# A change to a kernel

A Trainium2 kernel in Tile for eight cores. Each change is traced through the code before it is run; then its result is given, and at the end why.

## The inputs

From the reference program:

~~~python
D_MODEL = 1024
BATCH = 1
SEQ = 512
DEPTH = 2
CHUNK = 64
POOL_WIDTH = D_MODEL // 2
POOL_WINDOWS = (2, 4, 8, 16)
N_POOL_GROUPS = len(POOL_WINDOWS)
POOL_GROUP = POOL_WIDTH // N_POOL_GROUPS
SB_WIDTH = D_MODEL - POOL_WIDTH
SB_HEAD_DIM = 64
SB_HEADS = SB_WIDTH // SB_HEAD_DIM
Q_BLOCK = 128
IN_WIDTH = POOL_WIDTH + 3 * SB_WIDTH
D_FF = 2816
N_EXPERTS = 8
TOP_K = 2
EXPERT_FF = 2816
MOE_BLOCK = 256
N_DENSE = (DEPTH + 1) // 2
N_MOE = DEPTH // 2
DN_ALPHA = (2 * DEPTH) ** 0.25
DN_BETA = (8 * DEPTH) ** -0.25
LN_EPS = 1e-5
kernel_name = "hymba_pool_stickbreak_deepnorm_moe"
_drawn_inputs = setup_float32
def setup_float32(seed: int = 0) -> dict:
    key = jax.random.key(0)
    ks = jax.random.split(key, 24)
    f32 = jnp.float32
    nrm = lambda k, shape, s: jax.random.normal(k, shape, f32) * s
    x = jax.random.normal(ks[0], (BATCH, SEQ, D_MODEL), f32)
    ln_in_g = 1.0 + nrm(ks[1], (D_MODEL,), 0.02)
    ln_in_b = nrm(ks[2], (D_MODEL,), 0.02)
    w_in = nrm(ks[3], (DEPTH, D_MODEL, IN_WIDTH), D_MODEL ** -0.5)
    w_in = w_in.at[:, :, POOL_WIDTH + 2 * SB_WIDTH:].multiply(DN_BETA)
    pool_w = nrm(ks[4], (DEPTH, N_POOL_GROUPS, POOL_GROUP, POOL_GROUP), POOL_GROUP ** -0.5)
    pool_scale = 1.0 + nrm(ks[5], (DEPTH, POOL_WIDTH), 0.1)
    w_out = nrm(ks[6], (DEPTH, D_MODEL, D_MODEL), D_MODEL ** -0.5) * DN_BETA
    ln1_g = 1.0 + nrm(ks[7], (DEPTH, D_MODEL), 0.02)
    ln1_b = nrm(ks[8], (DEPTH, D_MODEL), 0.02)
    ffn_wg = nrm(ks[9], (N_DENSE, D_MODEL, D_FF), D_MODEL ** -0.5)
    ffn_wu = nrm(ks[10], (N_DENSE, D_MODEL, D_FF), D_MODEL ** -0.5)
    ffn_wd = nrm(ks[11], (N_DENSE, D_FF, D_MODEL), D_FF ** -0.5) * DN_BETA
    moe_router = nrm(ks[12], (N_MOE, D_MODEL, N_EXPERTS), D_MODEL ** -0.5)
    moe_wg = nrm(ks[13], (N_MOE, N_EXPERTS, D_MODEL, EXPERT_FF), D_MODEL ** -0.5)
    moe_wu = nrm(ks[14], (N_MOE, N_EXPERTS, D_MODEL, EXPERT_FF), D_MODEL ** -0.5)
    moe_wd = nrm(ks[15], (N_MOE, N_EXPERTS, EXPERT_FF, D_MODEL), EXPERT_FF ** -0.5) * DN_BETA
    ln2_g = 1.0 + nrm(ks[16], (DEPTH, D_MODEL), 0.02)
    ln2_b = nrm(ks[17], (DEPTH, D_MODEL), 0.02)
    return {"x": x, "ln_in_g": ln_in_g, "ln_in_b": ln_in_b, "w_in": w_in, "pool_w": pool_w,
            "pool_scale": pool_scale, "w_out": w_out, "ln1_g": ln1_g, "ln1_b": ln1_b,
            "ffn_wg": ffn_wg, "ffn_wu": ffn_wu, "ffn_wd": ffn_wd, "moe_router": moe_router,
            "moe_wg": moe_wg, "moe_wu": moe_wu, "moe_wd": moe_wd, "ln2_g": ln2_g, "ln2_b": ln2_b}
def setup_float32(seed=0):
    import zlib
    import numpy as np
    out = dict(_drawn_inputs(seed))
    spreads = {}
    factors = {}
    for name, (base, spread) in spreads.items():
        noise = np.random.default_rng([zlib.crc32(name.encode()), seed]).standard_normal(out[name].shape)
        drawn = base * np.exp(spread * noise) if base else spread * noise
        out[name] = __import__('jax').numpy.asarray(drawn.astype(out[name].dtype))
    for name, factor in factors.items():
        out[name] = (out[name] * factor).astype(out[name].dtype)
    return out
def setup_inputs():
    return {k: jnp.asarray(v).astype(jnp.bfloat16) for k, v in setup_float32(0).items()}
~~~

## The kernel

This version passes the check below. Parts that the changes do not touch are left out, as marked.

~~~python
import math
import contextlib
import numpy as np
import ml_dtypes
from concourse import mybir
import concourse.bass as bass
BF = mybir.dt.bfloat16
F32 = mybir.dt.float32
ACT = mybir.ActivationFunctionType
OP = mybir.AluOpType
AX = mybir.AxisListType
G = [list(range(8))]
SHARD = ("core_a", "core_b", "hbm")
ALPHA = math.sqrt(2.0)
EPS = 1e-5
C = 160
CAP = 160
NEG = -1.0e30
# ... lines 19 to 31 left out
def shared_consts():
    i = np.arange(128)
    ident = np.eye(128)
    negm = np.where(i[:, None] >= i[None, :], NEG, 0.0)
    negu = np.where(i[:, None] >= i[None, :], -1.0, 0.0)
    negones = -np.ones((128, 128))
    ones = np.ones((128, 128))
    ustrict = np.where(i[:, None] < i[None, :], 1.0, 0.0)
    slots = np.arange(C) + 1
    iota = np.broadcast_to(slots, (128, C))
    rep = np.concatenate([np.arange(128)] + [np.arange(128, C)] * 4) + 1
    iota2 = np.broadcast_to(rep, (128, rep.size))
# ... lines 44 to 50 stand in the diff
    for c in range(8):
        w = 2 ** (c // 2 + 1)
        d = i[None, :] - i[:, None]
        band = ((d >= 0) & (d < w)).astype(np.float64)
        cnt = np.minimum(i + 1, w)[None, :]
        b0 = band / cnt - np.eye(128)
# ... lines 57 to 69 stand in the diff
    V, S, P, T, SY = nc.vector, nc.scalar, nc.gpsimd, nc.tensor, nc.sync
    with contextlib.ExitStack() as es:
        cst = es.enter_context(tc.sbuf_pool(name="cst", bufs=1))
        sml = es.enter_context(tc.sbuf_pool(name="sml", bufs=1))
        exA = es.enter_context(tc.sbuf_pool(name="exA", bufs=3))
        wkes = contextlib.ExitStack()
        wk = wkes.enter_context(tc.sbuf_pool(name="wk", bufs=2))
        aes = contextlib.ExitStack()
        ap_ = aes.enter_context(tc.sbuf_pool(name="early", bufs=1, side="right"))
        exB = aes.enter_context(tc.sbuf_pool(name="exB", bufs=4, side="right"))
        ps = es.enter_context(tc.psum_pool(name="ps", bufs=7))
        pid = nc.partition_id()
        def bank(shape=(128, 512), dt=F32):
            return ps.tile(list(shape), dt, name="bank", tag="bank")
        def e8(shape, nm):
            return exA.tile(list(shape), BF, name=nm, tag="e8")
        def g8(shape, nm):
            return exB.tile(list(shape), BF, name=nm, tag="g8")
        def after(inst, on, sync=True):
# ... lines 89 to 92 left out
        sc_d = nc.inline_tensor(sc_np, name="shc")
        cc_d = nc.inline_tensor(cc_np, name="crc")
        NSC, NCC = sc_np.shape[1], cc_np.shape[2]
        xs = wk.tile([64, 1024], BF, name="xs", tag="b2", bufs=1)
        SY.dma_start(out=xs[:], in_=ins["x"][0])
# ... lines 98 to 100 left out
        S.dma_start(out=vrows[0:8, :], in_=rows(ins["ln_in_g"][:]))
        S.dma_start(out=vrows[8:16, :], in_=rows(ins["ln_in_b"][:]))
        shc = cst.tile([128, NSC], BF, name="shc")
        SY.dma_start(out=shc[:, 0:768], in_=sc_d[:, 0:768])
        ident = shc[:, 0:128]
        negm = shc[:, 128:256]
        negu = shc[:, 256:384]
        negones = shc[:, 384:512]
        ones = shc[:, 512:640]
        ustrict = shc[:, 640:768]
        iota = shc[:, 768:768 + C]
# ... lines 112 to 117 stand in the diff
            wqk.append(ap_.tile([128, 8, 128], BF, name=f"wqk{l}"))
            wuv.append(ap_.tile([128, 8, 128], BF, name=f"wuv{l}"))
        def load_win(l, on=None):
            a, b = wqk[l], wuv[l]
            for dst, c in ((a[:, :, 0:64], 512), (a[:, :, 64:128], 1024), (b[:, :, 0:64], 0), (b[:, :, 64:128], 1536)):
                i = SY.dma_start(out=dst, in_=w_in_v[l, :, :, bass.ds(pid * 64 + c, 64)])
                if on is not None:
                    after(i, on)
        load_win(0)
        crc = cst.tile([128, NCC], BF, name="crc")
        SY.dma_start(out=crc[:], in_=cc_d[bass.ds(pid, 1), :, :].rearrange("o p f -> p (o f)"))
# ... lines 129 to 136 stand in the diff
        wg0 = ap_.tile([128, 8, 352], BF, name="wg0")
        wu0 = ap_.tile([128, 8, 352], BF, name="wu0")
        wd0 = ap_.tile([128, 3, 8, 128], BF, name="wd0")
        rt = ap_.tile([128, 8, 8], BF, name="rt")
        wd_v = ins["ffn_wd"][0].rearrange("(r f) c -> f r c", r=8)
        MT = [(0, 128), (128, 128), (256, 96)]
        def load(on, dst, src):
            after(SY.dma_start(out=dst, in_=src), on)
        def load_wout(on, l):
            po = ap_.tile([128, 4, 128], BF, name=f"po{l}")
# ... lines 147 to 161 left out
        def load_late(on):
            load_win(1, on)
            for m, (o, n) in enumerate(MT):
# ... lines 165 to 169 left out
        for half in range(2):
            for k in range(8):
                chunks.append((wg, "moe_wg", k, half))
                if k < 5:
                    chunks.append((wu, "moe_wu", k, half))
        def load_expert(n, on):
            for _ in range(n):
                if not chunks:
                    return
                w, nm, k, half = chunks.pop(0)
                sl = slice(half * 1408, (half + 1) * 1408)
                i = SY.dma_start(out=w[k][:, sl], in_=ins[nm][0, 0, k * 128:(k + 1) * 128, sl])
# ... lines 182 to 185 left out
        S.preload_act_table_set("softplus")
        nh = cst.tile([128, 4], F32, name="nh")
        P.memset(nh[:], -0.5)
# ... lines 189 to 192 left out
        def warm(n, w=512):
            for _ in range(n):
                T.matmul(wbank[:, 0:w], lhsT=wz[:, 0:128], rhs=wz[:, 0:w], start=True, stop=True)
        VI = {"in_g": 0, "in_b": 1, "l1g0": 2, "l1g1": 3, "l1b0": 4, "l1b1": 5, "l2g0": 6, "l2b0": 7}
# ... lines 197 to 201 left out
        def vectors():
            b = bank((128, 72), BF)
            T.transpose(b[:], vrows[:], ident[0:72, 0:72])
            V.tensor_copy(vT[:], b[:])
            V.tensor_copy(vTf[:], vT[:])
            V.tensor_copy(vown[:], vTf[:, 0:64].rearrange("p (v k) -> p v k", k=8)[:, :, bass.ds(pid, 1)].rearrange("p v o -> p (v o)"))
            V.tensor_scalar(vowna[:], vown[:], ALPHA, None, OP.mult)
        def vcol(nm, k, f=False):
            c = VI[nm] * 8 + k
            return (vTf if f else vT)[:, c:c + 1]
        def send(cc, i, dst, src):
            inc = cc.remote_dma_broadcast_einops(dst, src, remote_sem=cc.sems[i], repeat="R p f -> S p R f")
            cc.wait_inc(cc.sems[i], inc, acquire=[dst])
            return cc.last_trigger
        def fold_pool_a(l):
            po, pp = stage[l]
            b = bank((128, 4, 128), BF)
            for g in range(4):
                T.transpose(b[:, g, :], pp[:, g, :], ident)
            ppT = wk.tile([128, 4, 128], BF, name="ppT", tag="ppT", bufs=1)
            for g in range(4):
                S.activation(ppT[:, g, :], b[:, g, :], ACT.Copy, scale=vTf[:, 64 + l * 4 + g:65 + l * 4 + g])
            return ppT
        def fold_pool_b(l, ppT):
            po, pp = stage[l]
            for q in range(2):
                b = bank((64, 4, 128))
# ... lines 229 to 231 left out
                (S.copy if l else V.tensor_copy)(weff[l][0:64, 4 * q:4 * q + 4, 0:128], b[:])
        def gb_cols(nm, gn, bn):
            t = cst.tile([128, 8, 2], BF, name=nm)
# ... lines 235 to 237 left out
        def corr_cols(ws, gbc, n):
            tiles = [(i, min(o, n - 128)) for i in range(len(ws)) for o in range(0, n, 128)]
            b = bank((128, len(tiles), 2))
            for q, (i, o) in enumerate(tiles):
                for k in range(8):
                    T.matmul(b[:, q, :], lhsT=ws[i][:, k, o:o + 128], rhs=gbc[:, k, :], start=(q == 0 and k == 0), stop=(k == 7), skip_group_check=True)
# ... lines 244 to 246 left out
        def corr_rows(nm, nw, n, col, tiles):
            c = cst.tile([2, nw, n], BF, name=f"cr{nm}")
            for i in range(nw):
                b = bank((2, n))
                for q, (j, o) in enumerate(tiles):
                    if j == i:
                        T.matmul(b[:, o:o + 128], lhsT=col[:, q, :], rhs=ident, start=True, stop=True)
                S.copy(c[:, i, :], b[:])
            corr[nm] = c
        def stats_of(r, cc, i, dst):
            sq = wk.tile([128, 256], BF, name="sq")
            V.tensor_tensor(sq[:], r, r, OP.mult)
            b = bank((128, 2, 2))
            for u in range(2):
                for j, s_ in enumerate((r, sq[:])):
                    T.matmul(b[:, u, j:j + 1], lhsT=s_[:, u * 128:(u + 1) * 128], rhs=ones[:, 0:1], start=True, stop=True)
            so = wk.tile([128, 4], F32, name="so")
            V.tensor_scalar(so[:], b[:].rearrange("p u j -> p (u j)"), 1.0 / 1024, None, OP.mult)
            return send(cc, i, dst, so[:])
        class Stats:
            def cols(self, sta, nm):
                s4 = wk.tile([128, 2, 2], F32, name="s4")
                V.tensor_reduce(s4[:].rearrange("p u j -> p (u j)"), sta.rearrange("p s f -> p f s"), AX.X, OP.add)
                c = wk.tile([128, 2], F32, name="c5")
                mu, var = s4[:, :, 0], c[:]
                V.tensor_tensor(var, mu, mu, OP.mult)
                V.scalar_tensor_tensor(var, s4[:, :, 1], EPS, var, OP.add, OP.subtract)
                V.tensor_scalar(var, var, EPS, None, OP.max)
                rsk = sml.tile([128, 2], F32, name=f"rsk{nm}")
                P.tensor_tensor(rsk[:], var, nh[:, 0:2], OP.pow)
                rw = wk.tile([128, 2, 5], BF, name="rw")
                V.tensor_copy(rw[:, :, 0], mu)
                V.tensor_tensor(rw[:, :, 1], var, rsk[:], OP.mult)
                V.tensor_copy(rw[:, :, 2], rsk[:])
                V.tensor_tensor(rw[:, :, 3], rsk[:], rw[:, :, 2], OP.subtract)
                V.tensor_tensor(rw[:, :, 4], mu, rsk[:], OP.mult)
                self.rs, self.rw, self.nm = rsk, rw, nm
                return self
            def rows_(self):
                b = bank((5, 256))
                for u in range(2):
                    T.matmul(b[:, u * 128:(u + 1) * 128], lhsT=self.rw[:, u, :], rhs=ident, start=True, stop=True)
                self.rows = sml.tile([5, 256], BF, name=f"rows{self.nm}")
                V.tensor_copy(self.rows[:], b[:])
            def rep_(self):
                b = bank((128, 2, 256))
                T.matmul(b[:, 0, :], lhsT=selrs, rhs=self.rows[:], start=True, stop=True)
                T.matmul(b[:, 1, :], lhsT=selmm, rhs=self.rows[:], start=True, stop=True)
                self.rep = wk.tile([128, 2, 256], F32, name="rep", bufs=2)
                S.copy(self.rep[:], b[:])
        def own_normed(r, st, gi, bi):
            t1 = wk.tile([128, 256], F32, name="t1", bufs=1)
            h = wk.tile([128, 256], BF, name="hown", bufs=2)
            V.tensor_tensor(t1[:], r, st.rep[:, 0, :], OP.mult)
            V.tensor_tensor(t1[:], t1[:], st.rep[:, 1, :], OP.subtract)
            V.tensor_scalar(h[:], t1[:], vowna[:, VI[gi]:VI[gi] + 1], vowna[:, VI[bi]:VI[bi] + 1], OP.mult, OP.add)
            return h
        class Mixer:
# ... lines 305 to 327 left out
            def qk_out(self, h):
                hs, b = slice(h * 256, (h + 1) * 256), self.bq[h]
                if self.l == 1:
                    st = self.st[h]
# ... lines 332 to 348 left out
            def uv_out(self, h):
                b = self.bu[h]
                if self.l == 1:
                    st = self.st[h]
# ... lines 353 to 383 left out
                at = wk.tile([128, 512], BF, name="at", bufs=2)
# ... lines 385 to 394 left out
            def pool(self):
# ... lines 396 to 402 left out
                inc = self.cc.remote_dma_broadcast_einops(dst, src, remote_sem=self.cc.sems[0], repeat="R p h f -> S p h R f")
                self.cc.wait_inc(self.cc.sems[0], inc, acquire=[dst])
# ... lines 405 to 409 left out
        with tc.collective(replica_groups=G, shared_outs=[xT[:], ya[:], ra[:], sta[0][:], sta[1][:]], sems=9) as cc:
            warm(WARM[0])
            stt = wk.tile([64, 2, 6], F32, name="stt", bufs=1)
            mv = wk.tile([64, 2], F32, name="mv", bufs=1)
            ve = wk.tile([64, 1], F32, name="ve", bufs=1)
            rs = wk.tile([64, 1], F32, name="rs", bufs=1)
# ... lines 416 to 424 left out
            V.tensor_scalar(xs[:], xs[:], mv[:, 0:1], rs[:], OP.subtract, OP.mult)
            xo = wk.tile([128, 8, 64], BF, name="xo", tag="ppT", bufs=1)
            for q in range(2):
                b = bank((128, 4, 64), BF)
                for i in range(4):
                    k = 4 * q + i
                    T.transpose(b[:, i, :], xs[:, k * 128:(k + 1) * 128], ident[0:64, 0:64])
                for i in range(4):
                    k = 4 * q + i
                    if i % 2 == 0:
                        S.activation(xo[:, k, :], b[:, i, :], ACT.Identity, bias=vT0[:, 8 + k:9 + k], scale=vT0[:, k:k + 1])
                    else:
                        V.tensor_scalar(xo[:, k, :], b[:, i, :], vT0[:, k:k + 1], vT0[:, 8 + k:9 + k], OP.mult, OP.add)
                trx = send(cc, 7 + q, xT[:, :, 4 * q:4 * q + 4, :].rearrange("p r k t -> p r (k t)"), xo[:, 4 * q:4 * q + 4, :].rearrange("p k t -> p (k t)"))
            load_early(trx)
            warm(WARM[1])
            mx = Mixer(0, xT, None, cc, ya)
# ... lines 442 to 462 left out
            S.preload_act_table_set("silu_and_others")
            ppT = fold_pool_a(0)
            def own_x(h):
                return xT[:, 4 * h:4 * h + 4, bass.ds(pid, 1), :].rearrange("p r o t -> p (r o) t")
            pre = []
            for h in range(2):
                q = wk.tile([128, 256], BF, name="pre")
                V.tensor_scalar(q[:].rearrange("p (r t) -> p r t", r=4), own_x(h), vowna[:, 2:3], None, OP.mult)
                pre.append(q)
# ... lines 472 to 476 left out
            for h in range(2):
                b = bank((128, 256))
                for r in range(8):
                    T.matmul(b[:], lhsT=weff[0][:, r, 0:128], rhs=ya[:, h, r, :], start=(r == 0), stop=(r == 7))
                wob.append(b)
            for h in range(2):
                b = wob[h]
                rg_ = wk.tile([128, 256], BF, name="rsc")
                V.scalar_tensor_tensor(rg_[:], b[:], vown[:, 2:3], pre[h][:], OP.mult, OP.add)
                send(cc, 3 + 2 * h, ra[:, h], rg_[:])
                V.scalar_tensor_tensor(r0[h][:].rearrange("p (r t) -> p r t", r=4), own_x(h), ALPHA, b[:].rearrange("p (r t) -> p r t", r=4), OP.mult, OP.add)
                trst = stats_of(r0[h][:], cc, 4 + 2 * h, sta[h][:])
# ... lines 489 to 494 left out
        with tc.collective(replica_groups=G, shared_outs=[gt[0][:], gt[1][:], gt[2][:], rb_[:], stb[0][:], stb[1][:]], sems=10) as cc:
            lst = [Stats(), Stats()]
            bs = {}
            def ffn_mm(h, m, i):
                o, n = MT[m]
                if i == 0:
                    bs[h, m] = bank((128, 2, 256))
                b = bs[h, m]
                for k in range(8):
                    T.matmul(b[0:n, i, :], lhsT=(wg0, wu0)[i][:, k, o:o + n], rhs=ra[:, h, k, :], start=(k == 0 and i == 0), stop=False, skip_group_check=True)
            tgs = {}
            def ffn_corr(h, m):
                o, n = MT[m]
                b = bs[h, m]
                for i in range(2):
                    T.matmul(b[0:n, i, :], lhsT=corr["gu"][:, i, o:o + n], rhs=lst[h].rows[0:2, :], start=False, stop=True, skip_group_check=True)
                tg = tgs[h, m] = wk.tile([128, 2, 256], BF, name="tg")
                V.tensor_tensor(tg[0:n], b[0:n], lst[h].rep[0:n, 0:1, :].broadcast_to([n, 2, 256]), OP.mult)
                sg = wk.tile([128, 256], BF, name="sg")
                S.activation(sg[0:n, :], tg[0:n, 0, :], ACT.Silu)
                return sg
            def ffn_out(h, m, sg):
                o, n = MT[m]
                G_ = wk.tile([128, 256], BF, name="G")
                V.tensor_tensor(G_[0:n, :], sg[0:n, :], tgs[h, m][0:n, 1, :], OP.mult)
                return send(cc, 3 * h + m, gt[m][0:n, h], G_[0:n, :])
# ... lines 521 to 550 left out
            S.preload_act_table_set("softplus")
            hg, hown, wdb = [], [], []
            for h in range(2):
                hown.append(own_normed(r0[h][:], lst[h], "l1g0", "l1b0"))
                q = wk.tile([128, 256], BF, name="pre")
                V.tensor_scalar(q[:], hown[h][:], vown[:, 6:7], None, OP.mult)
                hg.append(q)
            wdb = {}
            def down(h, m):
                o, n = MT[m]
                if m == 0:
                    wdb[h] = bank((128, 256))
                for r in range(8):
                    T.matmul(wdb[h][:], lhsT=wd0[0:n, m, r, :], rhs=gt[m][0:n, h, r, :], start=(m == 0 and r == 0), stop=(m == 2 and r == 7))
            def down_out(h):
                rg_ = wk.tile([128, 256], BF, name="rsc")
                V.scalar_tensor_tensor(rg_[:], wdb[h][:], vown[:, 6:7], hg[h][:], OP.mult, OP.add)
                send(cc, 6 + 2 * h, rb_[:, h], rg_[:])
                V.tensor_tensor(r1[h][:], wdb[h][:], hown[h][:], OP.add)
# ... lines 570 to 574 left out
            stats_of(r1[0][:], cc, 7, stb[0][:])
            down(1, 2)
            down_out(1)
            trst = stats_of(r1[1][:], cc, 9, stb[1][:])
            c2 = corr_cols((wqk[1], wuv[1]), gb2, 128)
            ppT = fold_pool_a(1)
            corr_rows("qkuv", 2, 128, *c2)
            fold_pool_b(1, ppT)
        rg = ap_.tile([128, 8, 8], BF, name="rg")
        rbt = ap_.tile([128, 8, 8], BF, name="rbt")
        gbR = cst.tile([128, 2, 8], F32, name="gbR")
        idR = cst.tile([128, 137], BF, name="idR")
        wTs = {}
        def router_a():
# ... lines 589 to 595 stand in the diff
                b = bank((128, 8))
# ... lines 597 to 602 stand in the diff
                b = bank((128, 4, 128), BF)
                for r in range(4):
                    T.transpose(b[:, r, :], weff[1][:, 4 * q + r, 0:128], ident)
                S.copy(wT[:, 4 * q:4 * q + 4, :], b[:])
            return wT
        def ext_b(wT):
            b = bank((128, 8, 16))
            for r in range(8):
                T.matmul(b[:, r, 0:9], lhsT=wT[:, r, :], rhs=idR[:, 128:137], start=True, stop=True)
            S.copy(weff[1][:, :, 128:137], b[:, :, 0:9])
        ya = e8((128, 2, 8, 256), "ya")
        rM = e8((128, 2, 8, 256), "rM")
        stM = [sml.tile([128, 8, 20], F32, name=f"stM{h}", bufs=1) for h in range(2)]
        lst = [Stats(), Stats()]
        with tc.collective(replica_groups=G, shared_outs=[ya[:], rM[:], stM[0][:], stM[1][:]], sems=7) as cc:
            mx = Mixer(1, rb_, lst, cc, ya)
            lst[0].cols(stb[0][:], "b0")
# ... lines 620 to 626 left out
            lst[1].cols(stb[1][:], "b1")
            mx.scores(0, 0)
            lst[1].rows_()
            mx.uv_out(0)
            router_a()
            wT = ext_a()
            lst[1].rep_()
            load_expert(10, f1)
            mx.qk_out(1)
            mx.uv_out(1)
# ... lines 637 to 645 stand in the diff
            mx.expo(0, 0)
            mx.y_out(0)
            mx.expo(1, 0)
            mx.expo(1, 1)
            mx.y_out(1)
            S.preload_act_table_set("silu_and_others")
            hown.append(own_normed(r1[1][:], lst[1], "l2g0", "l2b0"))
            wob = []
            for h in range(2):
                b = bank((128, 2, 137))
                for u in range(2):
                    T.matmul(b[:, u, :], lhsT=hown[h][:, u * 128:(u + 1) * 128], rhs=idR[:], start=(u == 0), stop=False, skip_group_check=True)
                wob.append(b)
            for h in range(2):
                b = wob[h]
                for u in range(2):
                    for r in range(8):
                        T.matmul(b[:, u, :], lhsT=ya[:, h, r, u * 128:(u + 1) * 128], rhs=weff[1][:, r, :], start=False, stop=(r == 7), skip_group_check=True)
# ... lines 664 to 667 left out
                for u in range(2):
                    S.activation(junk[:], b[:, u, 0:128], ACT.Square, accum_out=sto[:, u, 9:10])
                V.tensor_copy(sto[:, :, 0:9], b[:, :, 128:137])
                send(cc, 3 + 2 * h, rM[:, h], rtm[:].rearrange("p t f -> p (t f)"))
                trm = send(cc, 4 + 2 * h, stM[h][:], sto[:].rearrange("p t f -> p (t f)"))
# ... lines 673 to 677 left out
        gb = late.tile([64, 4, 1024], BF, name="gb")
        for i, nm in enumerate(("ln1_g", "ln1_b", "ln2_g", "ln2_b")):
            after(SY.dma_start(out=gb[:, i, :], in_=ins[nm][1:2, :].broadcast_to([64, 1024])), trm)
        load_expert(32, trm)
        wd = [late.tile([128, 2, 1024], BF, name=f"wd_{k}") for k in range(11)]
        for k in range(11):
            i = SY.dma_start(out=wd[k][:], in_=ins["moe_wd"][0, 0, k * 256:(k + 1) * 256, :].rearrange("(j p) d -> p j d", p=128))
            after(i, trm)
        st = sml.tile([128, 4, 10], F32, name="st", bufs=1)
        for h in range(2):
# ... lines 688 to 726 stand in the diff
        gate = mo.tile([128, 4], F32, name="gate", bufs=1)
        S.activation(gate[:], d2[:], ACT.Tanh, scale=0.5)
        pos = mo.tile([128, 4], F32, name="pos", bufs=1)
        V.scalar_tensor_tensor(pos[:], b[:], 1.0, mb[:], OP.add, OP.mult)
# ... lines 731 to 764 stand in the diff
                for k in range(8):
                    T.matmul(b[:, i, :], lhsT=wt[k][:, j * 128:(j + 1) * 128], rhs=hs[:, k, :], start=(k == 0), stop=(k == 7))
# ... lines 767 to 785 stand in the diff
            P2 = mo.tile([128, 4, C], BF, name="P2", tag="Pm", bufs=1)
            G2 = mo.tile([128, 4, 256], BF, name="G2", tag="Pg", bufs=1)
            for t in range(4):
                V.tensor_scalar(P2[:, t, 0:128], iota[:, 0:128], p2[:, t:t + 1], None, OP.is_equal)
                V.tensor_scalar(G2[:, t, 0:128], iota[:, 0:128], p2[:, t:t + 1], gate[:, t:t + 1], OP.is_equal, OP.mult)
            T2 = mo.tile([128, 8, C], BF, name="T2", tag="hs", bufs=1)
            b = bank((128, 4, 128), BF)
            for t in range(4):
                T.transpose(b[:, t, :], G2[:, t, 0:128], ident)
            V.tensor_copy(T2[:, 0:4, 0:128].rearrange("q t (s p) -> q s t p", p=16), b[:].rearrange("q a b -> q (a b)").rearrange("q (s t p) -> q s t p", s=8, t=4))
            A = e8((128, 32, 128), "ovA")
            for k in range(8):
                b = bank((128, 128))
                for t in range(4):
                    T.matmul(b[:], lhsT=xh[:, t, k * 128:(k + 1) * 128], rhs=P2[:, t, 0:128], start=(t == 0), stop=(t == 3))
                V.tensor_scalar(A[:, 22 + k, :], b[:], vcol("l1g1", k, True), vcol("l1b1", k, True), OP.mult, OP.add)
            for j in range(22):
                b = bank((128, 2, 128))
                for i, wt in enumerate((wg, wu)):
                    for k in range(8):
                        T.matmul(b[:, i, :], lhsT=wt[k][:, j * 128:(j + 1) * 128], rhs=A[:, 22 + k, :], start=(k == 0), stop=(k == 7))
                sg = mo.tile([128, C], BF, name="sge", bufs=3)
                S.activation(sg[:, 0:128], b[:, 0, :], ACT.Silu)
                V.tensor_tensor(A[:, j, :], b[:, 1, :], sg[:, 0:128], OP.mult)
            for h in range(2):
                sl = slice(h * 512, (h + 1) * 512)
                b = bank()
                for j in range(22):
                    T.matmul(b[:], lhsT=A[:, j, :], rhs=wd[j // 2][:, j % 2, sl], start=(j == 0), stop=(j == 21))
                y2 = mo.tile([128, 2, 512], BF, name="y2", tag="ysb", bufs=2)
                S.copy(y2[:, 0, :], b[:])
                s2 = mo.tile([128, 4, 512], BF, name="s2", tag="sc", bufs=1)
                for t in range(4):
                    b = bank()
                    T.matmul(b[:], lhsT=T2[:, t, 0:128], rhs=y2[:, 0, :], start=True, stop=True)
                    V.tensor_copy(s2[:, t, :], b[:])
                r2 = e8((64, 8, 512), "ovr")
                with tc.collective(replica_groups=G, shared_outs=[r2[:]], sems=1) as cc:
                    inc = cc.remote_dma_broadcast_einops(r2[:], s2[:], remote_sem=cc.sems[0], rearrange="R (S p) t d -> S (t p) R d", sizes={"p": 16})
                    cc.wait_inc(cc.sems[0], inc, acquire=[r2[:]])
                b = bank((64, 512))
                for r in range(8):
# ... lines 828 to 898 stand in the diff
            for blk in range(-(-(512 - CAP) // 128)):
                overflow(blk)
            rest()
~~~

## The check

Each version is built for the chip and then run in the instruction-level simulator with its race detector on. The run must end, and the outputs must be finite and agree with the reference within bounds. A version can fail by a data race, a semaphore race, a deadlock, NaN or inf, wrong values, a read of memory that it has not written, or a refusal by the build. The simulator fills memory that was never written with NaN and refuses most reads of bytes that still belong to an earlier tile. Tile gives a tile its slot at its first write; tiles of one tag take their slots in the order in which the code first writes them, while other ready work may be reordered; a deadlock over slots is found when the kernel is built.

## Change 1, to the kernel above

~~~diff
--- before.py
+++ after.py
@@ -44,7 +44,11 @@
     rep = np.zeros((128, 256))
     rep[2:4, 0:128] = 1.0
     rep[4, 128:256] = 1.0
-    return np.concatenate([ident, negm, negu, negones, ones, ustrict, iota, iota2, rep], axis=1).astype(bf16)
+    rsel = np.zeros((128, 4, 64))
+    for q in range(128):
+        for t in range(4):
+            rsel[q, t, t * 16 + q % 16] = 1.0
+    return np.concatenate([ident, negm, negu, negones, ones, ustrict, iota, iota2, rep, rsel.reshape(128, 256)], axis=1).astype(bf16)
 def core_consts():
     i = np.arange(128)
     out = []
@@ -57,13 +61,9 @@
         b1 = band / w - np.eye(128)
         d2 = d + 128
         boff = ((d2 >= 0) & (d2 < w)).astype(np.float64) / w
-        sel = np.zeros((128, 4, 64))
-        for q in range(64):
-            tok = 64 * c + q
-            sel[tok % 128, tok // 128, q] = 1.0
-        oneh = np.zeros((128, 8))
-        oneh[:, c] = 1.0
-        out.append(np.concatenate([b0, b1, boff, sel.reshape(128, 256), oneh], axis=1))
+        sel = np.zeros((128, 64))
+        sel[(64 * c + np.arange(64)) % 128, np.arange(64)] = 1.0
+        out.append(np.concatenate([b0, b1, boff, sel], axis=1))
     return np.stack(out).astype(bf16)
 def kernel(tc, ins, outs):
     nc = tc.nc
@@ -112,6 +112,7 @@
         iota2 = shc[:, 768 + C:768 + C + 256]
         selrs = shc[0:5, 1024 + C:1152 + C]
         selmm = shc[0:5, 1152 + C:1280 + C]
+        rsel = shc[:, 1280 + C:1536 + C].rearrange("p (t m) -> p t m", t=4)
         w_in_v = ins["w_in"].rearrange("l (k p) c -> l p k c", p=128)
         wqk, wuv = [], []
         for l in range(2):
@@ -129,8 +130,7 @@
         band0 = crc[:, 0:128]
         band1 = crc[:, 128:256]
         bandx = crc[:, 256:384]
-        sel = crc[:, 384:640].rearrange("p (t q) -> p t q", t=4)
-        oneh = crc[:, 640:648]
+        sel = crc[:, 384:448]
         SY.dma_start(out=shc[:, 768:NSC], in_=sc_d[:, 768:NSC])
         weff = [ap_.tile([128, 8, 137], BF, name=f"weff{l}") for l in range(2)]
         stage = {}
@@ -589,7 +589,6 @@
             V.tensor_tensor(rg[:], rt[:], vT[:, 24:32].unsqueeze(2).broadcast_to([128, 8, 8]), OP.mult)
             V.tensor_tensor(rbt[:], rt[:], vT[:, 40:48].unsqueeze(2).broadcast_to([128, 8, 8]), OP.mult)
             V.tensor_copy(idR[:, 0:128], ident)
-            V.tensor_copy(idR[:, 128:136], rg[:, bass.ds(pid, 1), :].rearrange("p o e -> p (o e)"))
             V.memset(idR[:, 136:137], 1.0)
         def router_b():
             for i, src in enumerate((rg, rbt)):
@@ -597,6 +596,7 @@
                 for k in range(8):
                     T.matmul(b[:], lhsT=ones, rhs=src[:, k, :], start=(k == 0), stop=(k == 7))
                 V.tensor_copy(gbR[:, i, :], b[:])
+            V.scalar_tensor_tensor(idR[:, 128:136], gbR[:, 0, :], -1.0 / 1024, rg[:, bass.ds(pid, 1), :].rearrange("p o e -> p (o e)"), OP.mult, OP.add)
         def ext_a():
             wT = wk.tile([128, 8, 128], BF, name="wT", tag="b2", bufs=1)
             for q in range(2):
@@ -637,9 +637,9 @@
             mx.suffix(0, 0)
             mx.scores(1, 0)
             mx.scores(1, 1)
+            router_b()
             ext_b(wT)
             mx.pool()
-            router_b()
             hown = [own_normed(r1[0][:], lst[0], "l2g0", "l2b0")]
             mx.suffix(1, 0)
             mx.suffix(1, 1)
@@ -688,39 +688,33 @@
             V.tensor_reduce(st[:, 2 * h:2 * h + 2, :].rearrange("p t f -> p (t f)"), stM[h][:].rearrange("p s f -> p f s"), AX.X, OP.add)
         wkes.close()
         mo = es.enter_context(tc.sbuf_pool(name="mo", bufs=1, reuse_waits="tile"))
-        mu = mo.tile([128, 4], F32, name="mu4", bufs=1)
-        V.tensor_scalar(mu[:], st[:, :, 8], 1.0 / 1024, None, OP.mult)
         va = mo.tile([128, 4], F32, name="va4", bufs=1)
-        V.tensor_tensor(va[:], mu[:], mu[:], OP.mult)
-        V.scalar_tensor_tensor(va[:], st[:, :, 9], 1.0 / 1024, va[:], OP.mult, OP.subtract)
+        V.scalar_tensor_tensor(va[:], st[:, :, 8], -1.0 / 1024 ** 2, st[:, :, 8], OP.mult, OP.mult)
+        V.scalar_tensor_tensor(va[:], st[:, :, 9], 1.0 / 1024, va[:], OP.mult, OP.add)
         V.tensor_scalar(va[:], va[:], 0.0, EPS, OP.max, OP.add)
         rs = mo.tile([128, 4], F32, name="rs4", bufs=1)
         P.tensor_tensor(rs[:], va[:], nh[:], OP.pow)
-        nmr = mo.tile([128, 4], F32, name="nmr", bufs=1)
-        V.scalar_tensor_tensor(nmr[:], mu[:], -1.0, rs[:], OP.mult, OP.mult)
-        xh = e8((128, 4, 1024), "xh")
-        for t in range(4):
-            S.activation(xh[:, t, :].rearrange("p (s c) -> p s c", s=8), rM[:, t // 2, :, (t % 2) * 128:(t % 2 + 1) * 128], ACT.Identity, bias=nmr[:, t:t + 1], scale=rs[:, t:t + 1])
+        mu = mo.tile([128, 4], F32, name="mu4", bufs=1)
+        V.tensor_scalar(mu[:], st[:, :, 8], 1.0 / 1024, None, OP.mult)
+        nmu = mo.tile([128, 4], BF, name="nmu", bufs=1)
+        V.tensor_scalar(nmu[:], st[:, :, 8], -1.0 / 1024, None, OP.mult)
         lg = mo.tile([128, 4, 8], F32, name="lg", bufs=1)
-        tm = mo.tile([128, 4, 8], F32, name="tm", bufs=1)
         def bt(ap):
             return ap.unsqueeze(2).broadcast_to([128, 4, 8])
-        def be(ap):
-            return ap.unsqueeze(1).broadcast_to([128, 4, 8])
-        V.tensor_tensor(tm[:], bt(mu[:]), be(gbR[:, 0, :]), OP.mult)
-        V.tensor_tensor(lg[:], st[:, :, 0:8], tm[:], OP.subtract)
-        V.tensor_tensor(lg[:], lg[:], bt(rs[:]), OP.mult)
-        V.tensor_tensor(lg[:], lg[:], be(gbR[:, 1, :]), OP.add)
+        for t in range(4):
+            V.scalar_tensor_tensor(lg[:, t, :], st[:, t, 0:8], rs[:, t:t + 1], gbR[:, 1, :], OP.mult, OP.add)
         m8 = mo.tile([128, 4, 8], F32, name="m8", bufs=1)
         for t in range(4):
             V.max(m8[:, t, :], lg[:, t, :])
         lo = lg[:, :, bass.ds(pid, 1)].rearrange("p t o -> p (t o)")
         mb = mo.tile([128, 4], BF, name="mb2", bufs=1)
         V.tensor_tensor(mb[:], lo, m8[:, :, 1], OP.is_ge)
+        warm(18)
         b = bank((128, 4))
         T.matmul(b[:], lhsT=ustrict, rhs=mb[:], start=True, stop=False, skip_group_check=True)
         for t in range(3):
             T.matmul(b[:, t + 1:4], lhsT=ones, rhs=mb[:, t:t + 1].broadcast_to([128, 3 - t]), start=False, stop=(t == 2), skip_group_check=True)
+        warm(4)
         d2 = mo.tile([128, 4], F32, name="d2", bufs=1)
         V.tensor_tensor(d2[:], m8[:, :, 1], m8[:, :, 0], OP.add)
         V.scalar_tensor_tensor(d2[:], lo, 2.0, d2[:], OP.mult, OP.subtract)
@@ -731,34 +725,65 @@
         Pm = mo.tile([128, 4, C], BF, name="Pm", tag="Pm", bufs=1)
         Pg = mo.tile([128, 4, 256], BF, name="Pg", tag="Pg", bufs=1)
         for t in range(4):
-            V.tensor_scalar(Pm[:, t, :], iota, pos[:, t:t + 1], None, OP.is_equal)
+            V.tensor_scalar(Pm[:, t, :], iota, pos[:, t:t + 1], rs[:, t:t + 1], OP.is_equal, OP.mult)
+        mrow = mo.tile([1, C], BF, name="mrow", bufs=1)
+        hs = mo.tile([128, 8, C], BF, name="hs", tag="hs", bufs=1)
+        def raw(k, t):
+            return rM[:, t // 2, k, (t % 2) * 128:(t % 2 + 1) * 128]
+        hb = [bank((128, 3, C)) for _ in range(3)]
+        for t in range(4):
+            for k in range(3):
+                T.matmul(hb[0][:, k, :], lhsT=raw(k, t), rhs=Pm[:, t, :], start=(k == 0 and t == 0), stop=False, skip_group_check=True)
+        b = bank((1, C))
+        for t in range(4):
+            T.matmul(b[:], lhsT=nmu[:, t:t + 1], rhs=Pm[:, t, :], start=(t == 0), stop=(t == 3))
+        V.tensor_copy(mrow[:], b[:])
+        for k in range(8):
+            o = hb[k // 3][:, k % 3, :]
+            if k >= 3:
+                for t in range(4):
+                    T.matmul(o, lhsT=raw(k, t), rhs=Pm[:, t, :], start=(k % 3 == 0 and t == 0), stop=False, skip_group_check=True)
+            if k in (5, 7):
+                for q in ((0, 1, 2, 3, 4, 5) if k == 5 else (6, 7)):
+                    T.matmul(hb[q // 3][:, q % 3, :], lhsT=ones[0:1, :], rhs=mrow[:], start=False, stop=True, skip_group_check=True)
+                    if q // 3 == 1:
+                        S.activation(hs[:, q, :], hb[q // 3][:, q % 3, :], ACT.Identity, bias=vcol("l1b1", q, True), scale=vcol("l1g1", q, True))
+                    else:
+                        V.tensor_scalar(hs[:, q, :], hb[q // 3][:, q % 3, :], vcol("l1g1", q, True), vcol("l1b1", q, True), OP.mult, OP.add)
+        GE = mo.tile([128, 22, C], BF, name="GE", tag="GE", bufs=1)
+        xh = e8((128, 4, 1024), "xh")
+        hx = mo.tile([128, 2, 512], BF, name="hx", tag="ysb", bufs=2)
         hr = mo.tile([64, 1024], BF, name="hr", bufs=1)
-        hrb = []
-        for h in range(2):
-            b = bank((64, 512))
+        nmr = mo.tile([128, 4], F32, name="nmr", bufs=1)
+        PT = mo.tile([128, 2, 4, 128], BF, name="PT", bufs=1)
+        need = mo.tile([1, 1], mybir.dt.int32, name="need", bufs=1)
+        def slots_needed():
+            mk = mo.tile([128, 4, 8], BF, name="mk", bufs=1)
+            V.tensor_tensor(mk[:], lg[:], bt(m8[:, :, 1]), OP.is_ge)
+            b = bank((1, 8))
             for t in range(4):
-                T.matmul(b[:], lhsT=sel[:, t, :], rhs=xh[:, t, h * 512:(h + 1) * 512], start=(t == 0), stop=(t == 3))
-            hrb.append(b)
-        hs = mo.tile([128, 8, C], BF, name="hs", tag="hs", bufs=1)
-        for k in range(8):
-            b = bank((128, C))
+                T.matmul(b[:], lhsT=ones[:, 0:1], rhs=mk[:, t, :], start=(t == 0), stop=(t == 3))
+            V.tensor_reduce(need[:], b[:], AX.X, OP.max)
+        def gate_matrix():
+            V.tensor_scalar(gate[:], gate[:], 0.5, 0.5, OP.mult, OP.add)
+            V.scalar_tensor_tensor(nmr[:], mu[:], -1.0, rs[:], OP.mult, OP.mult)
             for t in range(4):
-                T.matmul(b[:], lhsT=xh[:, t, k * 128:(k + 1) * 128], rhs=Pm[:, t, :], start=(t == 0), stop=(t == 3))
-            if k % 2 == 0:
-                S.activation(hs[:, k, :], b[:], ACT.Identity, bias=vcol("l1b1", k, True), scale=vcol("l1g1", k, True))
-            else:
-                V.tensor_scalar(hs[:, k, :], b[:], vcol("l1g1", k, True), vcol("l1b1", k, True), OP.mult, OP.add)
-        mk = mo.tile([128, 4, 8], BF, name="mk", bufs=1)
-        V.tensor_tensor(mk[:], lg[:], bt(m8[:, :, 1]), OP.is_ge)
-        b = bank((1, 8))
-        for t in range(4):
-            T.matmul(b[:], lhsT=ones[:, 0:1], rhs=mk[:, t, :], start=(t == 0), stop=(t == 3))
-        need = mo.tile([1, 1], mybir.dt.int32, name="need", bufs=1)
-        V.tensor_reduce(need[:], b[:], AX.X, OP.max)
-        V.tensor_scalar(gate[:], gate[:], 0.5, 0.5, OP.mult, OP.add)
-        for t in range(4):
-            V.tensor_scalar(Pg[:, t, :], iota2, pos[:, t:t + 1], gate[:, t:t + 1], OP.is_equal, OP.mult)
-        GE = mo.tile([128, 22, C], BF, name="GE", bufs=1)
+                V.tensor_scalar(Pg[:, t, :], iota2, pos[:, t:t + 1], gate[:, t:t + 1], OP.is_equal, OP.mult)
+        def normed(t, o):
+            S.activation(xh[:, t, o * 512:(o + 1) * 512].rearrange("p (s c) -> p s c", s=4), rM[:, t // 2, 4 * o:4 * o + 4, (t % 2) * 128:(t % 2 + 1) * 128], ACT.Identity, bias=nmr[:, t:t + 1], scale=rs[:, t:t + 1])
+        def residual():
+            V.tensor_copy(hx[:].rearrange("p c d -> p (c d)"), xh[:, bass.ds(pid // 2, 1), :].rearrange("p o d -> p (o d)"))
+            for o in range(0, 1024, 512):
+                b = bank((64, 512))
+                T.matmul(b[:], lhsT=sel, rhs=hx[:, o // 512, :], start=True, stop=True)
+                V.tensor_tensor(hr[:, o:o + 512], b[:], gb[:, 0, o:o + 512], OP.mult)
+            V.tensor_tensor(hr[:], hr[:], gb[:, 1, :], OP.add)
+            V.tensor_scalar(hr[:], hr[:], ALPHA, None, OP.mult)
+        def gate_matrix_t(k):
+            b = bank((128, 512), BF)
+            for t in range(4):
+                T.transpose(b[:, t * 128:(t + 1) * 128], Pg[:, t, k * 128:(k + 1) * 128], ident)
+            V.tensor_copy(PT[:, k].rearrange("q t (s p) -> q s t p", p=16), b[:].rearrange("q (s t p) -> q s t p", s=8, t=4))
         for j in range(22):
             b = bank((128, 2, C))
             for i, wt in enumerate((wg, wu)):
@@ -767,19 +792,18 @@
             sg = mo.tile([128, C], BF, name="sge", bufs=3)
             S.activation(sg[:], b[:, 0, :], ACT.Silu)
             V.tensor_tensor(GE[:, j, :], b[:, 1, :], sg[:], OP.mult)
-            if j == 8:
+            if j == 0:
+                gate_matrix()
+            if j == 1:
+                slots_needed()
+            if 2 <= j < 10:
+                normed((j - 2) // 2, j % 2)
+            if j == 11:
                 many = nc.values_load(need[0:1, 0:1], min_val=0, max_val=512)
-        for h in range(2):
-            tmp = mo.tile([64, 512], BF, name="tmpr")
-            V.tensor_tensor(tmp[:], hrb[h][:], gb[:, 0, h * 512:(h + 1) * 512], OP.mult)
-            V.tensor_tensor(tmp[:], tmp[:], gb[:, 1, h * 512:(h + 1) * 512], OP.add)
-            V.tensor_scalar(hr[:, h * 512:(h + 1) * 512], tmp[:], ALPHA, None, OP.mult)
-        PT = mo.tile([128, 2, 4, 128], BF, name="PT", bufs=1)
-        for k in range(2):
-            b = bank((128, 512), BF)
-            for t in range(4):
-                T.transpose(b[:, t * 128:(t + 1) * 128], Pg[:, t, k * 128:(k + 1) * 128], ident)
-            V.tensor_copy(PT[:, k].rearrange("q t (s p) -> q s t p", p=16), b[:].rearrange("q (s t p) -> q s t p", s=8, t=4))
+            if j in (12, 13):
+                gate_matrix_t(j - 12)
+            if j == 15:
+                residual()
         def overflow(blk):
             p2 = mo.tile([128, 4], F32, name="p2", tag="pos2", bufs=1)
             V.tensor_scalar(p2[:], pos[:], float(-(CAP + 128 * blk)), None, OP.add)
@@ -828,71 +852,105 @@
                     T.matmul(b[:], lhsT=ident[0:64, 0:64], rhs=r2[:, r, :], start=(r == 0), stop=(r == 7))
                 V.tensor_tensor(hr[:, sl], hr[:, sl], b[:], OP.add)
         def rest():
-            stt = mo.tile([64, 2, 6], F32, name="sttf", bufs=1)
-            ys, rcs, fin_b = {}, {}, []
-            def down0(h):
-                b = ys[h, 0] = bank()
-                for j in range(22):
-                    T.matmul(b[:], lhsT=GE[:, j, 0:128], rhs=wd[j // 2][:, j % 2, h * 512:(h + 1) * 512], start=(j == 0), stop=(j == 21))
+            pieces = [(0, 512), (512, 256), (768, 256)]
+            stt = mo.tile([64, 3, 6], F32, name="sttf", bufs=1)
+            rc = e8((128, 4, 1024), "rc")
+            rcs = [rc[:].rearrange("p t d -> p (t d)")[:, 4 * o:4 * (o + n)].rearrange("p (t d) -> p t d", t=4) for o, n in pieces]
+            fa = e8((128, 8, 512), "fa")
+            fas = [fa[0:64]] + [fa[64:128].rearrange("p r d -> p (r d)")[:, 2048 * q:2048 * (q + 1)].rearrange("p (r d) -> p r d", r=8) for q in range(2)]
+            fin = mo.tile([64, 1024], BF, name="fin", bufs=1)
+            ysb = [mo.tile([128, 2, 512], BF, name="ysb", tag="ysb", bufs=2) for _ in range(2)]
+            y0, fb, fg, scs = {}, {}, {}, {}
+            fgt = mo.tile([128, 8, C], BF, name="fgt", tag="hs", bufs=1)
+            def down0(q, lo=0, hi=22):
+                o, n = pieces[q]
+                if lo == 0:
+                    y0[q] = bank((128, n))
+                for j in range(lo, hi):
+                    T.matmul(y0[q][:], lhsT=GE[:, j, 0:128], rhs=wd[j // 2][:, j % 2, o:o + n], start=(j == 0), stop=(j == 21))
             def down1(h):
-                b = ys[h, 1] = bank()
+                b = bank()
                 for j in range(22):
                     q = j % 4
                     T.matmul(b[32 * q:32 * q + 32, :], lhsT=GE[:, j, 128:C], rhs=wd[j // 2][:, j % 2, h * 512:(h + 1) * 512], start=(j < 4), stop=(j >= 18), skip_group_check=True)
-            def y_copy(h):
-                ysb = ys[h] = mo.tile([128, 2, 512], BF, name="ysb", tag="ysb", bufs=2)
-                V.tensor_copy(ysb[:, 0, :], ys[h, 0][:])
-                S.copy(ysb[:, 1, :], ys[h, 1][:])
-            def scatter(cc, h):
-                sc = mo.tile([128, 4, 512], BF, name="sc", tag="sc", bufs=1)
+                S.copy(ysb[h][:, 1, :], b[:])
+            def y_copy(q):
+                o, n = pieces[q]
+                V.tensor_copy(ysb[o // 512][:, 0, o % 512:o % 512 + n], y0[q][:])
+            def scatter(cc, q):
+                o, n = pieces[q]
+                h, p = o // 512, o % 512
+                if q < 2:
+                    scs[0] = mo.tile([128, 4, 512], BF, name="sc", tag="sc", bufs=1)
+                sc = scs[0] if q == 0 else scs[0][:].rearrange("p (a t) d -> p a (t d)", a=2)[:, q - 1].rearrange("p (t d) -> p t d", t=4)
+                per = 512 // n
+                for g in range(4 // per):
+                    b = bank((128, per, n))
+                    for k in (1, 0):
+                        for i in range(per):
+                            T.matmul(b[:, i, :], lhsT=PT[:, k, g * per + i, :], rhs=ysb[h][:, k, p:p + n], start=(k == 1 and i == 0), stop=(k == 0), skip_group_check=True)
+                    if g % 2 == 0:
+                        S.copy(sc[:, g * per:(g + 1) * per, :], b[:])
+                    else:
+                        V.tensor_copy(sc[:, g * per:(g + 1) * per, :], b[:])
+                inc = cc.remote_dma_broadcast_einops(rcs[q], sc[:] if q == 0 else sc, remote_sem=cc.sems[q], rearrange="R (S p) t d -> S (R p) t d", sizes={"p": 16})
+                cc.wait_inc(cc.sems[q], inc, acquire=[rcs[q]])
+            def total(q):
+                o, n = pieces[q]
+                f = fb[q] = bank((64, n))
+                T.matmul(f[:], lhsT=ident[0:64, 0:64], rhs=hr[:, o:o + n], start=True, stop=False)
                 for t in range(4):
-                    b = bank()
-                    for k in range(2):
-                        T.matmul(b[:], lhsT=PT[:, k, t, :], rhs=ys[h][:, k, :], start=(k == 0), stop=(k == 1))
-                    if t % 2 == 0:
-                        S.copy(sc[:, t, :], b[:])
+                    T.matmul(f[:], lhsT=rsel[:, t, :], rhs=rcs[q][:, t, :], start=False, stop=(t == 3))
+                V.bn_stats(stt[:, q, :], f[:])
+                if q < 2:
+                    times_g(q)
+            def times_g(q):
+                o, n = pieces[q]
+                fg[q] = fgt[0:64].rearrange("p k c -> p (k c)")[:, o:o + n]
+                V.tensor_tensor(fg[q], fb[q][:], gb[:, 2, o:o + n], OP.mult)
+            with tc.collective(replica_groups=G, shared_outs=[rc[:], fa[:]], sems=6) as cc:
+                down0(0)
+                y_copy(0)
+                down1(0)
+                down1(1)
+                scatter(cc, 0)
+                down0(1)
+                y_copy(1)
+                down0(2, 0, 11)
+                scatter(cc, 1)
+                down0(2, 11, 22)
+                y_copy(2)
+                scatter(cc, 2)
+                total(0)
+                total(1)
+                warm(6)
+                total(2)
+                mv = mo.tile([64, 2], F32, name="mvf", bufs=1)
+                V.bn_aggr(mv[:], stt[:].rearrange("p a b -> p (a b)"))
+                ve = mo.tile([64, 1], F32, name="vef", bufs=1)
+                V.tensor_scalar(ve[:], mv[:, 1:2], EPS, None, OP.add)
+                rsf = mo.tile([64, 1], F32, name="rsf", bufs=1)
+                P.tensor_tensor(rsf[:], ve[:], nh[0:64, 0:1], OP.pow)
+                times_g(2)
+                nm = mo.tile([64, 1], F32, name="nmf", bufs=1)
+                V.scalar_tensor_tensor(nm[:], mv[:, 0:1], -1.0, rsf[:], OP.mult, OP.mult)
+                vb = mo.tile([128, 4, 256], BF, name="vb", tag="Pg", bufs=1)
+                vb = vb[0:64].rearrange("p t d -> p (t d)")
+                for q, (o, n) in enumerate(pieces):
+                    sl = slice(o, o + n)
+                    if q == 0:
+                        V.tensor_scalar(vb[:, sl], gb[:, 2, sl], nm[:], None, OP.mult)
                     else:
-                        V.tensor_copy(sc[:, t, :], b[:])
-                inc = cc.remote_dma_broadcast_einops(rcs[h][:], sc[:], remote_sem=cc.sems[h], rearrange="R (S p) t d -> S (t p) R d", sizes={"p": 16})
-                cc.wait_inc(cc.sems[h], inc, acquire=[rcs[h][:]])
-            def gather_sum(h):
-                f = bank((64, 512))
-                T.matmul(f[:], lhsT=ident[0:64, 0:64], rhs=hr[:, h * 512:(h + 1) * 512], start=True, stop=False)
-                for r in range(8):
-                    T.matmul(f[:], lhsT=ident[0:64, 0:64], rhs=rcs[h][:, r, :], start=False, stop=(r == 7))
-                V.bn_stats(stt[:, h, :], f[:])
-                fin_b.append(f)
-            for h in range(2):
-                rcs[h] = e8((64, 8, 512), f"rc{h}")
-            with tc.collective(replica_groups=G, shared_outs=[rcs[0][:], rcs[1][:]], sems=2) as cc:
-                down0(0)
-                down1(0)
-                y_copy(0)
-                down0(1)
-                scatter(cc, 0)
-                down1(1)
-                y_copy(1)
-                gather_sum(0)
-                scatter(cc, 1)
-                gather_sum(1)
-            mv = mo.tile([64, 2], F32, name="mvf", bufs=1)
-            V.bn_aggr(mv[:], stt[:].rearrange("p a b -> p (a b)"))
-            ve = mo.tile([64, 1], F32, name="vef", bufs=1)
-            V.tensor_scalar(ve[:], mv[:, 1:2], EPS, None, OP.add)
-            rsf = mo.tile([64, 1], F32, name="rsf", bufs=1)
-            P.tensor_tensor(rsf[:], ve[:], nh[0:64, 0:1], OP.pow)
-            fin = mo.tile([64, 1024], BF, name="fin", bufs=1)
-            for h in range(2):
-                sl = slice(h * 512, (h + 1) * 512)
-                V.tensor_scalar(fin[:, sl], fin_b[h][:], mv[:, 0:1], rsf[:], OP.subtract, OP.mult)
-                V.tensor_tensor(fin[:, sl], fin[:, sl], gb[:, 2, sl], OP.mult)
-                V.tensor_tensor(fin[:, sl], fin[:, sl], gb[:, 3, sl], OP.add)
-            for h in range(2):
-                sl = slice(h * 512, (h + 1) * 512)
-                fa = e8((64, 8, 512), "fa")
-                with tc.collective(replica_groups=G, shared_outs=[fa[:]], sems=1) as cc:
-                    send(cc, 0, fa[:], fin[:, sl])
-                SY.dma_start(out=outs[0][0][:, sl].rearrange("(r p) d -> p r d", p=64), in_=fa[:])
+                        S.activation(vb[:, sl], gb[:, 2, sl], ACT.Copy, scale=nm[:])
+                    if q == 0:
+                        S.activation(fg[q], fg[q], ACT.Copy, scale=rsf[:])
+                    else:
+                        V.tensor_scalar(fg[q], fg[q], rsf[:], None, OP.mult)
+                    V.tensor_tensor(vb[:, sl], vb[:, sl], gb[:, 3, sl], OP.add)
+                    V.tensor_tensor(fin[:, sl], fg[q], vb[:, sl], OP.add)
+                    send(cc, 3 + q, fas[q], fin[:, sl])
+            for q, (o, n) in enumerate(pieces):
+                SY.dma_start(out=outs[0][0][:, o:o + n].rearrange("(r p) d -> p r d", p=64), in_=fas[q])
         with tc.If(many <= CAP, preferred_fallthrough_block=True) as few:
             rest()
         with few.Else():
~~~

### Trace

1. Hunks in diff order.
   - `shared_consts` appends `rsel` (256 columns).
   - `core_consts` shrinks `sel` to 64 columns and drops `oneh`. The slices of `shc` and `crc` follow.
   - `router_a` loses the write of `idR[:, 128:136]`, `router_b` gains it, and `router_b` moves ahead of `ext_b`.
   - The statistics block drops `tm`/`be`, adds `nmu`, rebuilds `lg`, and adds `warm(18)` and `warm(4)`.
   - `Pm` carries `rs`. `hs` comes from raw `rM` through three shared banks `hb` plus `mrow`. `xh`, `need`, `Pg`, `PT` and `hr` move into the 22-trip loop.
   - `rest` uses three pieces, `rc` and `fa` (tag e8), `sc`, `fgt` (tag hs), `vb` (tag Pg), and one collective with 6 semaphores.

2. Constant offsets. The concatenation is 6·128 = 768, then 160, 256 and 256, giving 1440, then 256 more. `rsel` is cut at 1280+160 = 1440 to 1696. `shc[:, 768:NSC]` is loaded whole, so all of it is written. In `crc`, 3·128 = 384, then `sel` at 384:448, which matches. `cst` grows by 512 bytes and shrinks by 400. No printed line still reads `oneh`.

3. Does the new router column give the same logits? With s the column sum of `rg`, the old form was Σ r·rg − mu·s. The new column is rg − s/1024, so Σ r·(rg − s/1024) = Σ r·rg − mu·s. `gbR[:, 0, :]` is written by `tensor_copy` just before the `scalar_tensor_tensor`. `ext_b` reads `idR[:, 128:137]` after it, and so does the later `rhs=idR[:]`. Column 136 still comes from the memset in `router_a`. The extra bf16 rounding is of the size `rg` already has. Order and algebra hold.

4. Statistics. `va` = −s²/1024² + q/1024, then max and EPS: the same variance. `lg` = st·rs + gbR[:,1], with mean subtraction now inside st. `rs` is written by GpSimd before its readers, and Tile supplies the wait. `mu` is still made in fp32; `nmu` in bf16 is used only for slot means.

5. `warm` after `wkes.close()`: could `wz` or `wbank` be gone? Their allocation lies in lines 189 to 192, which are left out. `ps` has 7 banks, so the eighth is available to `wbank`. No printed line frees either; the place stays a residual risk.

6. The `hb` banks. Each is 3·160·4 = 1920 bytes, inside 2048. In `hb[0]` the order is t outer, k inner. At t=0, k=0 `start=True` clears the bank. k=1 and k=2 then find clear bits and overwrite; t=1..3 accumulate. In `hb[1]`, k=3, t=0 starts; k=4 and k=5 overwrite at t=0. `hb[2]` starts at k=6. No second start hits an open group, as the Trainium skill's PSUM page requires of groups sharing a bank. The mean matmul (K=1) adds −mu·rs with `start=False`. Evacuations alternate with matmuls in one bank, and Tile serializes a same-bank pair of engines.

7. Value of `hs`. `raw(k, t)` is tokens by 128 features of sender k, as `send(... rM[:, h] ...)` lays out. Contracting with `Pm`·rs gives x·rs per slot, and `nmu` against the same `Pm` gives −mu·rs. An empty slot gives zero in both. Rounding rs to bf16 scales a token by at most about 0.4 percent. `mrow` is written before its matmuls. Banks live: 3 of `hb` plus one, against 7.

8. Loop additions. At j=0 `gate_matrix` writes `gate`, `nmr` and `Pg`. At j=1 `need` is written. j=2..9 call `normed(0,0)` through `normed(3,1)`, filling all 4·1024 of `xh`. `many` is loaded at j=11. j=12 and 13 transpose `Pg`. j=15 runs `residual`. Each reader follows its writer, and `overflow` meets complete `xh`, `gate` and `hr`. For core 5, tokens 320..383 lie in t=2 = 5//2, partitions 64..127, and `sel` marks (320+q)%128 = 64+q. The selection is right.

9. Tags. `hx` and the two `ysb` share two slots. The first write of the second `ysb` (in `down1(1)`) comes long after `hx` is first written, and `hx` is last read by the `residual` matmuls. `fgt` follows `hs`, whose last reader is the j=21 matmul, or follows `T2`. `vb` follows `Pg`, read last by the transposes or after `G2`. For e8, `xh` stays live for `overflow`; `rc` and `fa` take the other two of three slots, with `ya` and `rM` finished by j=9. In `overflow`, `ovA` and `ovr` use those two, and finish before `rest`. No cycle appears.

10. Scatter geometry. `PT[q, t, s·16+p]` is token s·64+t·16+p. The send puts sender R's rows S·16+p on receiver S at partition R·16+p. `rsel[q, t, t·16+q%16]` sums the eight R into row t·16+p. For partition 37, t=2: R=2, p=5, row 37, token 37 of the block. Correct. `rcs` cover columns 0:2048, 2048:3072 and 3072:4096, disjoint.

11. Banks and `sc` in `scatter`. For n=256, per=2 and two groups run. k=1, i=0 starts; k=1, i=1 overwrites; k=0 adds to both. Piece 2 writes the second half of piece 1's `sc` (a=1), so it does not overwrite bytes being sent. Piece 1 takes a new `sc`, whose slot waits for piece 0's send. Each of `sems[0..5]` serves one transfer only, so no wait can be met by another increment.

12. Could the final send reach a peer's `fa` too early, or overlap `rc`? `fa` is a separate tile in `shared_outs`. `fas[0]` is partitions 0..63; the other two are column halves of partitions 64..127. Each is acquired by its own `wait_inc`, and each output DMA reads only its piece. A send also needs `stt` from all three `total` calls, so all peers have entered the collective.

13. Final norm. Counts 512, 256 and 256 go to `bn_stats`. Equal weighting by `bn_aggr` would spoil the mean, but the Trainium skill does not say how it weights; six values per piece leave room for counts. `fin` = f·g·rs + (−mu·rs·g + b), as before. At most three `fb` banks are held while at most a few others live. The pairs of SBUF inputs start at partition 0, so the Vector quadrant hazard does not arise.

14. Weighing: no certain fault has appeared. The remaining doubts are the unseen home of `wz`, the unequal `bn_stats` pieces and the `pid // 2` slice. The riskiest new access is the shared `hb` accumulation, closed by `start=(k % 3 == 0 and t == 0)`. The forecast is that it passes.

Verdict before the run: it passes the check (chance of passing: 77 in 100).

### Result

The version passed the check.

## Why change 1 passed

A near version deadlocked:

~~~text
concourse.bass_interp.DeadlockException: Deadlock detected!
Tile fa1_1956 (needed by I-1961, InstRemoteDMABroadcastHostgenTriggerAnt from kernel.py::911) is waiting for a slot of tag 'e8' of pool 'exA' (bufs=3); all of that tag's slots are held by fa0_1955, rc_1954, xh_1449.
Tile sc_2090 (needed by I-2096, InstTensorCopy from kernel.py::893) is waiting for a slot of tag 'sc' (without tag= or offset=, a tile's tag is its name) of pool 'mo' (bufs=1); all of that tag's slots are held by sc_2035.
If the tiles on a line above must be live at the same time, raise bufs= for their tag or give some of them another tag.
[cut]
~~~

From that version to this one:

~~~diff
--- before.py
+++ after.py
@@ -857,6 +857,6 @@
             rc = e8((128, 4, 1024), "rc")
             rcs = [rc[:].rearrange("p t d -> p (t d)")[:, 4 * o:4 * (o + n)].rearrange("p (t d) -> p t d", t=4) for o, n in pieces]
-            fa = [e8((64, 8, 512), f"fa{h}") for h in range(2)]
-            fas = [fa[0][:]] + [fa[1][:].rearrange("p r d -> p (r d)")[:, 2048 * q:2048 * (q + 1)].rearrange("p (r d) -> p r d", r=8) for q in range(2)]
+            fa = e8((128, 8, 512), "fa")
+            fas = [fa[0:64]] + [fa[64:128].rearrange("p r d -> p (r d)")[:, 2048 * q:2048 * (q + 1)].rearrange("p (r d) -> p r d", r=8) for q in range(2)]
             fin = mo.tile([64, 1024], BF, name="fin", bufs=1)
             ysb = [mo.tile([128, 2, 512], BF, name="ysb", tag="ysb", bufs=2) for _ in range(2)]
@@ -909,5 +909,5 @@
                 fg[q] = fgt[0:64].rearrange("p k c -> p (k c)")[:, o:o + n]
                 V.tensor_tensor(fg[q], fb[q][:], gb[:, 2, o:o + n], OP.mult)
-            with tc.collective(replica_groups=G, shared_outs=[rc[:], fa[0][:], fa[1][:]], sems=6) as cc:
+            with tc.collective(replica_groups=G, shared_outs=[rc[:], fa[:]], sems=6) as cc:
                 down0(0)
                 y_copy(0)
~~~

The easiest place to break was tag "e8" of pool exA, declared `bufs=3`. While `rest` runs in the first arm, `xh` still holds a slot: the `Else` arm's `overflow` reads it in `lhsT=xh[:, t, k * 128:(k + 1) * 128]`. `rc` and `fa` therefore have two slots between them.

The near version asked for three: `rc`, `fa0` and `fa1`. Its message names `fa1_1956` as waiting and fa0_1955, rc_1954 and xh_1449 as the holders. I-1961 is charged to kernel.py::911, which by the diff header is the `with tc.collective(...)` line, so likely every tile in `shared_outs` needs its slot when the collective opens. Nothing later frees one, because `rc` and both `fa` are used inside that same collective.

The second entry, sc_2090 behind sc_2035, is likely a consequence: the send that reads the first `sc` belongs to the stalled collective.

The line that keeps it right is `fa = e8((128, 8, 512), "fa")`. One tile of 8192 bytes per partition carries piece 0 in partitions 0 to 63, and pieces 1 and 2 as 2048-element halves in partitions 64 to 127. Live tiles are then three on three slots. The rule comes from the message together with `bufs=3`. The stop was at build, so the near version gives nothing to run on a chip.

The trace in hindsight. The forecast was right. Step 9 decided it: "`xh` stays live for `overflow`; `rc` and `fa` take the other two of three slots", exactly the count that the near version exceeds by one. Step 12 gives the matching layout; by the code its two column halves are 2048 elements each.



Step 14 put the shared `hb` banks first as the risk, while the near run shows the slot count was the tight one. Step 5 rested on left-out lines for `wz` and `wbank`, and step 13 left the `bn_aggr` weighting to a guess. The pass shows that neither of those doubts nor the `pid // 2` slice broke the check in the simulator. It does not show how `bn_aggr` weights the pieces, because the outputs only had to agree within bounds, and the chip was not run.

To carry over. When a change adds or splits tiles of a shared tag inside one arm of an If, count every tile of that tag live when the collective opens, including one kept alive by the other arm, against its `bufs`.
